# A change to a kernel

A Trainium2 kernel in raw Bass. Each change is traced through the code before it is run; then its result is given, and at the end why.

## The inputs

From the reference program:

~~~python
D_MODEL = 1024
BATCH = 1
SEQ = 512
DEPTH = 2
CHUNK = 64
NORM_EPS = 1e-6
CONV_K = 4
D_FF = 2816
N_MOD = 9
GDN_HEADS = 4
GDN_DK = 128
GDN_DV = 128
GDN_WIDTH = GDN_HEADS * GDN_DV
GDN_CONV_CH = 2 * GDN_HEADS * GDN_DK + GDN_WIDTH
MLA_HEADS = 4
MLA_Q_RANK = 384
MLA_KV_RANK = 256
MLA_NOPE = 128
MLA_ROPE = 64
MLA_DV = 128
MLA_WIDTH = MLA_HEADS * MLA_DV
ROPE_THETA = 10000.0
Q_BLOCK = 128
MIX_WIDTH = GDN_WIDTH + MLA_WIDTH
EVEN_SPLITS = (GDN_CONV_CH, GDN_WIDTH, GDN_HEADS, GDN_HEADS, MLA_Q_RANK, MLA_KV_RANK, MLA_ROPE)
EVEN_IN = GDN_CONV_CH + GDN_WIDTH + 2 * GDN_HEADS + MLA_Q_RANK + MLA_KV_RANK + MLA_ROPE
SSD_D_INNER = 2 * D_MODEL
SSD_HEADDIM = 64
SSD_HEADS = SSD_D_INNER // SSD_HEADDIM
SSD_GROUPS = 4
SSD_STATE = 128
SSD_CONV_CH = SSD_D_INNER + 2 * SSD_GROUPS * SSD_STATE
ODD_SPLITS = (SSD_D_INNER, SSD_CONV_CH, SSD_HEADS)
ODD_IN = SSD_D_INNER + SSD_CONV_CH + SSD_HEADS
N_EVEN = (DEPTH + 1) // 2
N_ODD = DEPTH // 2
~~~

The reference program's inputs, by name, type and shape:

~~~text
x: float32 [1, 512, 1024]
c: float32 [1, 1024]
positions: int32 [1, 512]
ada_w: float32 [2, 1024, 9216]
ada_b: float32 [2, 9216]
norm_g: float32 [2, 3, 1024]
ffn_w1: float32 [2, 2, 1024, 2816]
ffn_w3: float32 [2, 2, 1024, 2816]
ffn_w2: float32 [2, 2, 2816, 1024]
ev_w_in: float32 [1, 1024, 2760]
gdn_conv_w: float32 [1, 4, 1536]
gdn_A_log: float32 [1, 4]
gdn_dt_bias: float32 [1, 4]
gdn_norm_g: float32 [1, 128]
mla_q_norm_g: float32 [1, 384]
mla_w_uq: float32 [1, 384, 4, 192]
mla_kv_norm_g: float32 [1, 256]
mla_w_ukv: float32 [1, 256, 4, 256]
ev_w_out: float32 [1, 1024, 1024]
ssd_w_in: float32 [1, 1024, 5152]
ssd_conv_w: float32 [1, 4, 3072]
ssd_conv_b: float32 [1, 3072]
ssd_A_log: float32 [1, 32]
ssd_dt_bias: float32 [1, 32]
ssd_D: float32 [1, 32]
ssd_norm_g: float32 [1, 2048]
ssd_w_out: float32 [1, 2048, 1024]
final_g: float32 [1024]
~~~

## The kernel

This version passes the check below. Parts that the changes do not touch are left out, as marked.

~~~python
from contextlib import ExitStack
import numpy as np
import concourse.bass as bass
from concourse import mybir
F32 = mybir.dt.float32
F32R = mybir.dt.float32r
BF16 = mybir.dt.bfloat16
I32 = mybir.dt.int32
U8 = mybir.dt.uint8
ALU = mybir.AluOpType
ACT = mybir.ActivationFunctionType
AX_X = mybir.AxisListType.X
P = 128
D = 1024
SEQ = 512
DEPTH = 2
D_FF = 2816
EPS = 1e-6
KT = D // P
FT = D_FF // P
CH = 128
NB = SEQ // CH
HEADS = 4
GDN_TILES = 3 * HEADS
EV_FIRST = 1 + 3 + 2 + 1
EV_TILES = EV_FIRST + GDN_TILES + HEADS
MLA_RANKS = (384, 256)
SSD_H = 32
SSD_G = 4
SSD_XT = 16
SSD_CONV = SSD_XT + 2 * SSD_G
OD_TILES = 1 + SSD_CONV + SSD_XT
RAW, HL = 4, 2
BIG_NEG = -3.0e38
LEVELS = [1, 2, 4, 8, 16, 32, 64]
PI = float(np.float32(3.1415925))
ROUND = 12582912.0
# ... lines 38 to 54 left out
ADA_COLS = 384
ADA_G = 3 * D // ADA_COLS
ADA_SLOTS = KT * ADA_COLS // SEQ
ADA_NORM = -(-2 * D // ADA_COLS)
ADA_AT = {"down0": (8, 4), "down1": (24, 2), "down2": (32, 4)}
# ... lines 60 to 65 left out
NVEC = _c
# ... lines 67 to 69 left out
MIDS = 44
NT0 = MIDS - KT
class Tally:
    def __init__(self, sem, n=0):
        self.sem, self.n, self.k = sem, n, 0
    def inc(self, ins):
        ins.then_inc(self.sem, 1)
        self.n = self.n + 1
        self.k += 1
    def enter(self, i, per):
        self.base, self.per, self.k0 = self.n, per, self.k
        self.n = self.base + i * per
    def leave(self, count):
        assert self.k - self.k0 == self.per, (self.k - self.k0, self.per)
        self.n = self.base + count * self.per
def one(ap):
    return ap.rearrange("p a n -> p (a n)")
def build(nc, src, out, dbg):
    ctx = ExitStack()
    with ctx:
        def sb(name, shape, dt=F32):
            return ctx.enter_context(nc.sbuf_tensor(name, shape, dt))
        def sem(name):
            return ctx.enter_context(nc.semaphore(name))
        with nc.sbuf_tensor("h_f", [P, 16, SEQ], F32) as h_f:
            pass
        with nc.sbuf_tensor("ada_w_sb", [P, 2, KT, ADA_COLS], F32) as ada_sb:
# ... lines 97 to 99 left out
        with nc.sbuf_tensor("mid_f", [P, MIDS, SEQ], F32) as mid:
            pass
        mid_hi = sb("mid_hi", [P, FT, SEQ], F32R)
        mid_lo = sb("mid_lo", [P, FT, SEQ], F32R)
        x = sb("x_sb", [P, KT, SEQ])
        raw = sb("weight_raw", [P, RAW, 11 * P])
        whi = sb("weight_hi", [P, HL, 11 * P], F32R)
        wlo = sb("weight_lo", [P, HL, 11 * P], F32R)
        ada_acc = sb("ada_acc", [P, 2, ADA_COLS])
        tmp = sb("tmp", [P, 2, SEQ])
        gate_s = sb("gate_s", [P, 2, SEQ])
        sq = sb("sq", [P, 2, SEQ])
        ssacc = sb("ssacc", [P, SEQ])
        rstd = sb("rstd", [P, SEQ])
        vec = sb("vec", [P, NVEC])
        mod = sb("mod", [P, 144])
        moda = sb("moda", [P, 48])
        cact = sb("cact", [P, KT])
        ident = sb("ident", [P, P])
        ones = sb("ones", [P, P])
        tri = sb("tri", [P, P])
        rot = sb("rot", [P, P])
        ident_b = sb("ident_b", [P, P], BF16)
        neg_b = sb("neg_b", [P, P], BF16)
        pos_b = sb("pos_b", [P, P], BF16)
        lvl = sb("lvl", [P, 2 * len(LEVELS), P], U8)
        qmask = sb("qmask", [P, P])
        pos = sb("pos", [P, SEQ], I32)
        small = sb("small", [P, 10, P])
        cols = sb("cols", [P, 16])
        hstate = sb("hstate", [P, NB - 1, SEQ])
        epsc = sb("epsc", [P, 4])
        pick = sb("pick", [96, 32], BF16)
        ps = [ctx.enter_context(nc.psum_tensor(f"bank{i}", [P, SEQ], F32)) for i in range(8)]
        const_in = sem("const_in"); vec_in = sem("vec_in"); x_in = sem("x_in"); stored = sem("stored"); dbg_out = sem("dbg_out")
        raw_full = [sem(f"raw_full{i}") for i in range(RAW)]
        hi_done = sem("weight_hi_done"); lo_done = sem("weight_lo_done")
        unit_done = sem("unit_done"); act_hi = sem("act_weight_hi")
        ada_full = [sem("ada_full0"), sem("ada_full1")]
        ada_first_full = [sem(f"ada_first_full{g}") for g in range(ADA_G)]
        ada_done = sem("ada_acc_done"); mod_sum = sem("mod_summed")
        consts = sem("consts_ready"); cact_done = sem("cact_done")
        x_ready = sem("x_ready"); sq_done = sem("sq_done"); ss_add = sem("ss_add"); ss_sum = sem("ss_summed")
        rstd_ready = sem("rstd_ready"); ln_ready = sem("ln_ready")
        ht_ready = sem("h_scaled"); hhi_done = sem("h_hi_done"); hlo_done = sem("h_lo_done")
        silu_done = sem("silu_done"); prod_done = sem("prod_done")
        midhi_done = sem("mid_hi_done"); midlo_done = sem("mid_lo_done")
        dve_step = sem("dve_step"); act_step = sem("act_step")
        out_ready = sem("out_ready")
        S = {}
        def named(*names):
            for n in names:
                S[n] = sem(n)
        named("evin_free", "evsilu", "z_silu", "gate_a", "l2sq", "l2ln", "l2sum", "l2r", "l2done", "ba_t", "ba_sb", "ba_e", "g_done",
              "gc_ps", "gc_sb", "gcrow_ps", "gcrow_sb", "glast_ps", "gcols", "gcols2",
# ... lines 155 to 165 left out
        def vcol(name, i=0):
            return vec[:, VEC[name] + i:VEC[name] + i + 1]
        block = ctx.enter_context(nc.Block())
        def used(u):
            return u + 1 + HL
        def x_at(n, m):
            return KT * n + m + 1
        def ss_at(n, m):
            return KT * n + m + 1 + 2
        def gd(name):
            i = ["beta", "g", "gc", "nbeta", "nbe", "ke", "egl", "ngc", "eg", "glast", "z", "t0", "t1", "t2", "t3",
                 "t4", "t5"].index(name)
            return small[:, i // 8, (i % 8) * 16:(i % 8) * 16 + 16]
        def sd(name):
            return small[:, ["dt", "da", "acs", "nacs", "de", "cd", "t0", "t1", "t2", "t3"].index(name), :]
# ... lines 181 to 183 left out
        lvl_in = h_f[:, 12:16, :].rearrange("p a n -> p (a n)")[:, 0:2 * len(LEVELS) * P].bitcast(I32)
        def ada_first(g):
            slot = ADA_SLOTS * g if g <= ADA_NORM else 16
            return mid[:, slot:slot + ADA_SLOTS, :].rearrange("p a n -> p (a n)").rearrange("p (k n) -> p k n", k=KT)
        def norm_t(kt):
            return mid[:, NT0 + kt, :]
        def xde_at(q):
            return rstd[:, :] if q % 2 == 0 else acc_flat
        def hst(g, b):
            return h_f[:, 8 + 3 * (g % 2) + b - 1, :]
        def xtok(g, b):
            return h_f[:, 4 * (g % 2) + b, :]
        def g_at(h):
            return gate_s[:, h % 4, :] if h % 4 < 2 else h_f[:, 12 + h % 4, :]
# ... lines 198 to 204 left out
        def aux_bank(n):
            return ps[3 if n % 2 == 0 else 7]
        def state_no(g, b):
            return 3 * g + b
        def chunk(b):
            return slice(b * CH, (b + 1) * CH)
        NQ = len(LEVELS) * HEADS
        inv_seq = [(lv, h) for lv in range(len(LEVELS)) for h in range(HEADS)]
        def lat_hi(q):
            return mid_hi[:, LAT_HI + q, :]
        def lat_lo(q):
            return mid_lo[:, CQ0 + q - FT, :]
        sine, cosine, rope_t = hstate[:, 0, :], hstate[:, 1, :], hstate[:, 2, :]
        att_seq = [(h, b) for h in range(HEADS) for b in range(NB)]
        NA = len(att_seq)
        PIECES = [(kind, b) for b in range(NB) for kind in ("old", "new", "out") if b or kind != "old"]
# ... lines 221 to 223 left out
        def pj_ready(t):
            u, v = PHASES["uq"][0], PHASES["ukv"][0]
            if t < 6:
                return (unit_done, used(u + t // 2)) if t % 2 else (S["pj_ps"], t // 2 + 1)
            if t < 10:
                return (unit_done, used(v)) if t == 9 else (S["pj_ps"], t - 6 + 4)
            return (unit_done, used(v + 1)) if t == 13 else (S["pj_ps"], t - 10 + 7)
        @block.sync
        def _(sp):
            def unit(u, w_ap, nk):
                u0, di = u
                s = u0 % RAW
                sp.wait_ge(lo_done, u0 + di + 1)
                sp.dma_start(raw[:, s, 0:nk * P], w_ap).then_inc(raw_full[s], 16)
            def run(name, w, f=None, extra=None):
                u0, n, nk = PHASES[name]
                n4 = n // 4 if n >= 8 else 0
                def at(j):
                    a = w[f] if f is not None else w
                    return a[bass.ds(j, 1), :, :].rearrange("a p n -> (a p) n")
                if n4:
                    with sp.Fori(0, n4) as i:
                        for j in range(4):
                            unit((u0 + j, i * 4), at(i * 4 + j), nk)
# ... lines 248 to 251 left out
            def ada(g0, gi):
                sp.wait_ge(ada_done, g0 + gi + 1)
                sp.dma_start(ada_sb[:, g0 % 2, :, :],
                             src["ada"][bass.ds(g0 + gi, 1), :, :].rearrange("a p (k n) -> (a p) k n", k=KT)
                             ).then_inc(ada_full[g0 % 2], 16)
            def ada_extra(name):
                g0, per = ADA_AT[name]
                u0 = PHASES[name][0]
                def extra(i, j):
                    if j == 1:
                        sp.wait_ge(unit_done, used(u0 - 1))
                    if j in (1, 3):
                        h = per // 2
                        for q in range(h):
                            ada(g0 + (j // 2) * h + q, i * per)
                return extra
            def ada_start(g):
                sp.dma_start(ada_first(g), src["ada"][g].rearrange("p (k n) -> p k n", k=KT)).then_inc(ada_first_full[g], 16)
            for g in range(ADA_NORM):
                ada_start(g)
            u0, n, nk = PHASES["up0"]
            for j in range(4):
                sp.dma_start(raw[:, j, 0:nk * P], src["up"][0, j]).then_inc(raw_full[j], 16)
            sp.wait_ge(ada_done, ADA_NORM + 2)
            sp.wait_ge(hlo_done, KT)
            for g in range(ADA_NORM, ADA_G):
                ada_start(g)
            with sp.Fori(1, n // 4) as i:
                for j in range(4):
                    unit((u0 + j, i * 4), src["up"][0][bass.ds(i * 4 + j, 1), :, :].rearrange("a p n -> (a p) n"), nk)
            run("down0", src["down"], 0, ada_extra("down0"))
            run("ev_in", src["ev_in"])
            run("uq", src["uq"])
            run("ukv", src["ukv"])
            run("ev_out", src["ev_out"])
            run("up1", src["up"], 1)
            run("down1", src["down"], 1, ada_extra("down1"))
            run("up2", src["up"], 2)
            run("down2", src["down"], 2, ada_extra("down2"))
            run("od_in", src["od_in"])
            run("od_out", src["od_out"])
            run("up3", src["up"], 3)
            run("down3", src["down"], 3)
            for kt in range(KT):
                sp.wait_ge(out_ready, kt + 1)
                sp.dma_start(out[kt], mid[:, kt, :]).then_inc(stored, 16)
            sp.wait_ge(stored, 16 * KT)
        @block.gpsimd
        def _(pool):
            pool.sem_inc(lo_done, RAW)
            def unit(u0, di, nk, a0, p0):
                s, h = u0 % RAW, u0 % HL
                if a0 is None:
                    pool.wait_ge(raw_full[s], (u0 // RAW + 1) * 16 + di * (16 // RAW))
                    pool.wait_ge(unit_done, u0 + di + 1)
                    pool.tensor_tensor(whi[:, h, 0:nk * P], raw[:, s, 0:nk * P], ones[:, 0:1].to_broadcast([P, nk * P]),
                                       ALU.mult).then_inc(hi_done, 1)
                    pool.wait_ge(hi_done, p0 + di + 1)
                else:
                    pool.wait_ge(act_hi, a0 + di + 1)
                pool.tensor_tensor(wlo[:, h, 0:nk * P], raw[:, s, 0:nk * P], whi[:, h, 0:nk * P].bitcast(F32),
                                   ALU.subtract).then_inc(lo_done, 1)
            def ssd_core():
                pool.wait_ge(S["cb_sb"], SSD_G)
                def add(j):
                    g, t = divmod(j, 4)
                    pool.wait_ge(S["ysq"], j + 1)
                    if t:
                        if t > 1:
                            pool.wait_ge(S["yss"], 3 * g + t - 1)
                        acc = mid[:, SZ0 + 4 * g, :]
                        pool.tensor_tensor(acc, acc, mid[:, SZ0 + j, :], ALU.add).then_inc(S["yss"], 1)
                for j in range(SSD_XT):
                    for h in (2 * j, 2 * j + 1):
                        pool.wait_ge(S["L_sb"], h + 1)
                        if h >= 4:
                            pool.wait_ge(S["yd_ps"], h - 3)
                        pool.tensor_tensor(g_at(h), tmp[:, h % 2, :], mid[:, B0 + h // 8, :], ALU.mult).then_inc(S["G_sb"], 1)
                    if j >= 2:
                        add(j - 2)
                add(SSD_XT - 2)
                add(SSD_XT - 1)
            for name, (u0, n, nk) in PHASES.items():
                n4 = n // 4 if n >= 8 else 0
                a0, p0 = HI_AT[name]
                def at(j, di):
                    unit(u0 + j, di, nk, None if a0 is None else a0 + j, None if p0 is None else p0 + j)
                first = 0
                if name == "od_out":
                    at(0, 0)
                    at(1, 0)
                    ssd_core()
                    at(2, 0)
                    at(3, 0)
                    first = 1
                if n4:
                    with pool.Fori(first, n4) as i:
                        for j in range(4):
                            at(j, i * 4)
                for j in range(4 * n4, n):
                    at(j, 0)
        @block.tensor
        def _(pe):
            mm = pe.matmul
            pe.sem_inc(unit_done, HL)
            pe.sem_inc(mod_sum, 2)
            pe.wait_ge(consts, 1)
            def split_ready(u0, di):
                pe.wait_ge(lo_done, u0 + di + 1 + RAW)
            def passes(bank, u0, k, hi, lo, start, stop, w_at=None):
                s = u0 % HL
                c = slice(k * P, (k + 1) * P) if w_at is None else w_at
                mm(bank, wlo[:, s, c], hi, start=start, stop=False)
                mm(bank, whi[:, s, c], lo, start=False, stop=False)
                return mm(bank, whi[:, s, c], hi, start=False, stop=stop)
            def first_pair(u0, n):
                for w in range(2):
                    split_ready(u0 + w, 0)
                for k in range(KT):
                    c = slice(k * P, (k + 1) * P)
                    pe.wait_ge(hhi_done, KT * n + k + 1)
                    for w in range(2):
# ... lines 374 to 380 left out
            def ffn_up(f):
                u0, n, nk = PHASES[f"up{f}"]
                q0 = FT * f
                def body(i, first):
                    for t in range(2):
                        pe.wait_ge(prod_done, q0 + i * 2 + t + 1)
                        if first and t == 0:
                            first_pair(u0, {0: 0, 1: 2, 2: 3, 3: 5}[f])
                            continue
                        for w in range(2):
                            uu = u0 + 2 * t + w
                            split_ready(uu, i * 4)
                            for k in range(KT):
                                last = passes(ps[2 * t + w][:, :], uu, k, h_hi[:, k, :], h_lo[:, k, :], k == 0, k == KT - 1)
                            last.then_inc(unit_done, 1)
                body(0, True)
                with pe.Fori(1, n // 4) as i:
                    body(i, False)
            def mod_group(g0, gi):
                pe.wait_ge(ada_done, g0 + gi + 1 + 2)
                for c in range(3):
                    last = mm(ps[6][:, bass.ds(3 * g0 + c + gi * 3, 1)],
                              ada_acc[:, g0 % 2, c * P:(c + 1) * P], ones[:, 0:1], start=True, stop=True)
                last.then_inc(mod_sum, 1)
            def ffn_down(f):
                name = f"down{f}"
                u0, n, nk = PHASES[name]
                nv = {0: 1, 1: 3, 2: 4, 3: 6}[f]
                def body(i, first):
                    for t in range(2):
                        pe.wait_ge(x_ready, x_at(nv, 0) + i * 2 + t - 2)
                        for w in range(2):
                            uu = u0 + 2 * t + w
                            split_ready(uu, i * 4)
                            if first and t == 0:
                                pe.wait_ge(midlo_done, FT * f + 11 * (w + 1))
                            for k in range(11):
                                kk = 11 * w + k
                                last = passes(ps[4 + t][:, :], uu, k, mid_hi[:, kk, :], mid_lo[:, kk, :], kk == 0, kk == 21)
                            last.then_inc(unit_done, 1)
                        if name in ADA_AT:
                            g0, per = ADA_AT[name]
                            for q in range(per // 2):
                                mod_group(g0 + t * (per // 2) + q, i * per)
                body(0, True)
                with pe.Fori(1, n // 4) as i:
                    body(i, False)
            def norm_sum(n):
                pe.wait_ge(ss_add, ss_at(n, KT - 1))
                mm(ps[7][:, :], ones[:, :], ssacc[:, :], start=True, stop=True).then_inc(ss_sum, 1)
            for m in range(KT):
                pe.wait_ge(sq_done, m + 1)
                mm(ps[7][:, :], ones[:, :], sq[:, m % 2, :], start=m == 0, stop=m == KT - 1).then_inc(ss_add, 1)
            for g in range(ADA_NORM):
                mod_group(g, 0)
            ffn_up(0)
            for g in range(ADA_NORM, ADA_G):
                mod_group(g, 0)
            ffn_down(0)
            norm_sum(1)
            u0, n, nk = PHASES["ev_in"]
            def proj_tile(u0, j, di, bank, free, freed):
                pe.wait_ge(free, freed + di + 1)
                split_ready(u0 + j, di)
                for k in range(KT):
                    last = passes(ps[bank][:, :], u0 + j, k, h_hi[:, k, :], h_lo[:, k, :], k == 0, k == KT - 1)
                last.then_inc(unit_done, 1)
            def latent_sum(a, nt):
                for t in range(nt):
                    q = 3 * a + t
                    pe.wait_ge(S["rsq"], q + 1)
                    if q >= 3:
                        pe.wait_ge(S["rln"], 1)
                    mm(ps[6][:, :], ones[:, :], sq[:, q % 2, :], start=t == 0, stop=t == nt - 1).then_inc(S["rsum"], 1)
            pe.wait_ge(S["evin_free"], 2)
            first_pair(u0, 1)
# ... lines 457 to 460 left out
            for b in range(NB):
                last = pe.transpose(ps[7][:, 8 * b:8 * b + 8], rows[0:8, b * CH:(b + 1) * CH], ident[0:8, 0:8])
            last.then_inc(S["ba_t"], 1)
            latent_sum(1, 2)
# ... lines 465 to 467 left out
            def l2_sums(t0):
                for t in range(t0, t0 + 4):
                    pe.wait_ge(S["l2sq"], t + 1)
                    if t >= 4:
                        pe.wait_ge(S["l2ln"], t - 3)
                    mm(ps[4 + t % 4][:, :], ones[:, :], mid[:, L2 + t, :], start=True, stop=True).then_inc(S["l2sum"], 1)
            pe.wait_ge(S["g_done"], 1)
            mm(ps[4][:, 0:16], tri[:, :], gd("g"), start=True, stop=True).then_inc(S["gc_ps"], 1)
            for k in range(HEADS):
                j = EV_FIRST + GDN_TILES + k
# ... lines 478 to 494 left out
            def pj_bank():
                if tile >= 4:
                    pe.wait_ge(S["pj_free"], tile - 3)
                else:
                    pe.wait_ge(S["l2ln"], 5 + tile)
                return ps[4 + tile % 4][:, :]
# ... lines 501 to 536 left out
            for h in range(HEADS):
# ... lines 538 to 561 left out
                if h < 3:
                    if h:
                        pe.wait_ge(S["rope"], h)
                    mm(ps[7][:, :], rot[:, :], mid[:, (QPE0, QPE0 + 1, KPE)[h], :], start=True, stop=True).then_inc(S["rot_ps"], 1)
            pe.wait_ge(S["hd_free"], 4 * HEADS)
            pe.wait_ge(S["hd_exp"], 3 * HEADS)
            def inv_y(q):
                lv, h = inv_seq[q]
                pe.wait_ge(S["inv_up"], q + 1)
                if q >= 2:
                    pe.wait_ge(S["y_sb"], q - 1)
                for b in range(NB):
                    tok = chunk(b)
                    last = mm(ps[q % 2][:, tok], h_f[:, 0 + h, tok], mid[:, MT0 + h, tok], start=True, stop=True)
                last.then_inc(S["y_ps"], 1)
# ... lines 577 to 596 left out
            def scan_piece(kind, b):
# ... lines 598 to 621 left out
                elif kind == "sums":
                    for h in (b, b + 1):
                        pe.wait_ge(S["osq"], h + 1)
                        if h >= 2:
                            pe.wait_ge(S["oln"], h - 1)
                        mm(ps[h % 2][:, :], ones[:, :], mid[:, Q0 + h, :], start=True, stop=True).then_inc(S["osum"], 1)
            def att_scores(q):
                h, b = att_seq[q]
                nk = (b + 1) * CH
                tok = chunk(b)
                half = slice(64 * (h % 2), 64 * (h % 2) + 64)
                if q >= 2:
                    pe.wait_ge(S["sc_exp"], q - 1)
                bank = ps[2 + q % 2][:, 0:nk]
                mm(bank, mid[:, QN0 + h, tok], mid[:, KN0 + h, 0:nk], start=True, stop=False)
                mm(bank, mid[half, QPE0 + h // 2, tok], mid[half, KPE, 0:nk], start=False, stop=True).then_inc(S["sc_ps"], 1)
            def att_turn(q):
                h, b = att_seq[q]
                pe.wait_ge(S["sc_norm"], q + 1)
                if q >= 2:
                    pe.wait_ge(S["pt_sb"], q - 1)
                for kb in range(b + 1):
                    last = pe.transpose(ps[4 + q % 2][:, chunk(kb)], probs[q % 2][:, chunk(kb)], ident[:, :])
                last.then_inc(S["pt_ps"], 1)
            def att_values(q):
                h, b = att_seq[q]
                pe.wait_ge(S["pt_sb"], q + 1)
                if b == 0 and h >= 2:
                    pe.wait_ge(S["av_lo"], h - 1)
                for kb in range(b + 1):
                    last = mm(ps[6 + h % 2][:, chunk(b)], mid[:, VM0 + kb, h * P:(h + 1) * P], probs_t[q % 2][:, chunk(kb)],
                              start=kb == 0, stop=kb == b)
                last.then_inc(S["av_ps"], 1)
# ... lines 655 to 691 left out
            def before_core(k):
                if k == 1:
                    pe.wait_ge(S["da_sb"], 1)
                    mm(ps[5][:, 0:P], tri[:, :], sd("da"), start=True, stop=True).then_inc(S["acs_ps"], 1)
                elif k == 2:
                    pe.wait_ge(S["acs_sb"], 1)
# ... lines 698 to 701 left out
                    last.then_inc(S["acr_ps"], 1)
                    mm(ps[7][:, 0:P], ident[:, P - 1:P].to_broadcast([P, P]), sd("acs"), start=True, stop=True).then_inc(S["acl_ps"], 1)
                elif 4 <= k < 4 + NB - 1:
                    b = k - 4
# ... lines 706 to 732 left out
            def ssd_L(h):
                if h >= 2:
                    pe.wait_ge(S["L_sb"], h - 1)
                mm(ps[h % 2][:, :], pick[:, h:h + 1].to_broadcast([96, P]), decay_rows, start=True, stop=False)
                mm(ps[h % 2][:, :], ident_b[:, :], neg_b[:, :].unsqueeze(1).to_broadcast([P, NB, P]), start=False, stop=True
                   ).then_inc(S["L_ps"], 1)
            def ssd_E(j):
                if j:
                    pe.wait_ge(S["E_sb"], j)
                if j % 4 == 0 and j > 4:
                    pe.wait_ge(S["yln"], j // 4 - 1)
                for par in range(2):
                    last = mm(ps[2][64 * par:64 * par + 64, CH:SEQ], pick[:, 2 * j + par:2 * j + par + 1].to_broadcast([96, 64]),
                              decay_rows[:, CH:SEQ], start=True, stop=True)
                last.then_inc(S["E_ps"], 1)
            def aux(n):
                kind, g, b = aux_all[n]
                if n >= 2:
                    pe.wait_ge(S["aux_sb"], n - 1)
                if kind == "tok":
                    for t in range(4):
                        last = pe.transpose(aux_bank(n)[:, t * P:(t + 1) * P], mid[:, 4 * g + t, chunk(b)], ident[:, :])
                else:
                    pe.wait_ge(S["xde"], state_no(g, b) + 1)
                    last = mm(aux_bank(n)[:, :], mid[:, MIDS - 4 + b, g * P:(g + 1) * P], xde_at(state_no(g, b)), start=True, stop=True)
                last.then_inc(S["aux_ps"], 1)
# ... lines 759 to 776 left out
            def group_sum(g):
                pe.wait_ge(S["yss"], 3 * g + 3)
                pe.wait_ge(S["E_sb"], min(4 * g + 8, SSD_XT))
                mm(ps[2][:, :], ones[:, :], mid[:, SZ0 + 4 * g, :], start=True, stop=True).then_inc(S["ysum"], 1)
            ssd_L(0)
            ssd_L(1)
# ... lines 783 to 806 left out
                    split_ready(uu, 0)
                    for k in range(8):
                        kk = 8 * w + k
                        if m == 0:
                            pe.wait_ge(S["ylo"], kk + 1)
                        last = passes(ps[4 + m % 2][:, :], uu, k, mid_hi[:, kk, :], mid_lo[:, kk, :], kk == 0, kk == 15)
                    last.then_inc(unit_done, 1)
            norm_sum(5)
            ffn_up(3)
            ffn_down(3)
            norm_sum(6)
        @block.scalar
        def _(act):
            fn = act.activation
            step = Tally(act_step)
            act.dma_start(vec[:, :], src["vec"]).then_inc(vec_in, 16)
            for d, a in ((ident[:, :], src["ident"]), (ones[:, :], src["ones"]),
                         (tri[:, :], src["tri"]), (rot[:, :], src["rot"]), (qmask[:, :], src["qmask"]),
                         (tmp[:, 0, 0:P], src["neg"]), (tmp[:, 0, P:2 * P], src["pos_mask"]),
                         (lvl_in, src["lvl"])):
                act.dma_start(d, a).then_inc(const_in, 16)
            act.dma_start(pos[:, :], src["positions"].to_broadcast([P, SEQ])).then_inc(const_in, 16)
            for kt in range(KT):
                act.dma_start(x[:, kt, :], src["x"][kt]).then_inc(x_in, 16)
            act.wait_ge(vec_in, 16)
            fn(cact[:, :], vec[:, VEC["c"]:VEC["c"] + KT], ACT.Silu).then_inc(cact_done, 1)
            act.wait_ge(x_in, 16 * KT)
            def squares(n, m, dm):
                act.wait_ge(x_ready, x_at(n, m) + dm)
                act.wait_ge(ss_add, KT * n + m + 1 + dm)
                fn(sq[:, m % 2, :], x[:, bass.ds(m + dm, 1), :].rearrange("p a n -> p (a n)"), ACT.Square
                   ).then_inc(sq_done, 1)
            def inv_root(dst, bank, n_mean, read, ready, count):
                fn(dst, bank, ACT.Ln, bias=epsc[:, 0:1], scale=1.0 / n_mean).then_inc(read, 1)
                act.wait_ge(read, count)
                fn(dst, dst, ACT.Exp, scale=-0.5).then_inc(ready, 1)
            def norm(n):
                if n:
                    act.wait_ge(ss_sum, n)
                else:
                    act.wait_ge(ss_add, ss_at(0, KT - 1))
                inv_root(rstd[:, :], ps[7][:, :], D, ln_ready, rstd_ready, n + 1)
                if n < 6:
                    for kt in range(KT):
                        act.wait_ge(ht_ready, KT * n + kt + 1)
                        fn(h_hi[:, kt, :], norm_t(kt), ACT.Identity,
                           bias=mod[:, 24 * n + kt:24 * n + kt + 1]).then_inc(hhi_done, 1)
            def weight_hi(name, j, di=0):
                u0, n, nk = PHASES[name]
                s = (u0 + j) % RAW
                act.wait_ge(raw_full[s], ((u0 + j) // RAW + 1) * 16 + di * (16 // RAW))
                act.wait_ge(unit_done, u0 + j + di + 1)
                act.copy(whi[:, (u0 + j) % HL, 0:nk * P], raw[:, s, 0:nk * P]).then_inc(act_hi, 1)
            def ffn_up(f):
                name = f"up{f}"
                u0, n, nk = PHASES[name]
                q0 = FT * f
                def body(i, ahead):
                    for t in range(2):
                        ahead(i, t, 0)
                        act.wait_ge(unit_done, used(u0 + 2 * t) + i * 4)
                        act.wait_ge(prod_done, q0 + t + 1 + i * 2)
                        fn(gate_s[:, t, :], ps[2 * t][:, :], ACT.Silu).then_inc(silu_done, 1)
                        ahead(i, t, 1)
                        act.wait_ge(prod_done, q0 + t + 3 + i * 2)
                        act.copy(one(mid_hi[:, bass.ds(i * 2 + t, 1), :]), tmp[:, t, :]).then_inc(midhi_done, 1)
                with act.Fori(0, n // 4 - 1) as i:
                    body(i, lambda i, t, w: weight_hi(name, 2 * t + w + 2, i * 4))
                last = n // 4 - 1
                body(last, lambda i, t, w: weight_hi(name, n - 2 + w) if t == 0 else weight_hi(f"down{f}", w))
            def first_hi(following, w):
                if following:
                    weight_hi(following, w)
            def ffn_down(f, nv, following):
                name = f"down{f}"
                with act.Fori(0, KT // 2 - 1) as i:
                    for t in range(2):
                        weight_hi(name, 2 * t + 2, i * 4)
                        weight_hi(name, 2 * t + 3, i * 4)
                        squares(nv, t, i * 2)
                weight_hi(name, 14)
                weight_hi(name, 15)
                squares(nv, KT - 2, 0)
                first_hi(following, 0)
                squares(nv, KT - 1, 0)
                first_hi(following, 1)
# ... lines 893 to 918 left out
            fn(gd("t2"), gd("t0"), ACT.Exp, scale=-1.0).then_inc(S["gate_a"], 1)
            fn(cols[:, 0:4], vec[:, VEC["g_alog"]:VEC["g_alog"] + 4], ACT.Exp).then_inc(S["gate_a"], 1)
            with act.Fori(0, 3) as i:
                for j in range(4):
# ... lines 923 to 928 left out
            for t in range(8):
                act.wait_ge(S["l2sum"], t + 1)
                fn(mid[:, L2 + t, :], ps[4 + t % 4][:, :], ACT.Ln, bias=epsc[:, 0:1]).then_inc(S["l2ln"], 1)
            for t in range(8):
                act.wait_ge(S["l2ln"], t + 1)
                fn(mid[:, L2 + t, :], mid[:, L2 + t, :], ACT.Exp, scale=-0.5,
                   bias=epsc[:, 1:2] if t < HEADS else epsc[:, 2:3]).then_inc(S["l2r"], 1)
            act.wait_ge(S["gcols"], 1)
            fn(gd("ke"), gd("t0"), ACT.Exp).then_inc(S["gate_a"], 1)
# ... lines 938 to 944 left out
            for h in range(HEADS):
# ... lines 946 to 955 left out
                last.then_inc(S["hd_exp"], 1)
                fn(tmp[:, h % 2, :], ps[2][:, :], ACT.Exp).then_inc(S["hd_exp"], 1)
            for q in range(NQ):
                act.wait_ge(S["y_ps"], q + 1)
                act.copy(h_f[:, 8 + q % HEADS, :], ps[q % 2][:, :]).then_inc(S["y_sb"], 1)
            scale = float((P + 64) ** -0.5)
            def scan_piece(kind, b):
                if kind == "new":
                    act.wait_ge(S["vn_ps"], b + 1)
                    if b:
                        act.wait_ge(S["o_ps"], b)
                    act.copy(tmp[:, 1, :], ps[0][:, :]).then_inc(S["vn_sb"], 1)
                elif kind == "out":
                    act.wait_ge(S["o_ps"], b + 1)
# ... lines 970 to 975 left out
                elif kind == "sums":
                    for h in (b, b + 1):
                        act.wait_ge(S["osum"], h + 1)
                        fn(mid[:, K0 + h, :], ps[h % 2][:, :], ACT.Ln, bias=epsc[:, 0:1], scale=1.0 / P).then_inc(S["oln"], 1)
                    if b:
                        for h in range(HEADS):
# ... lines 982 to 1027 left out
            fn(sd("t2"), sd("t1"), ACT.Exp, scale=-1.0).then_inc(S["dt_a"], 1)
            fn(sd("t3")[:, 0:SSD_H], vec[:, VEC["s_alog"]:VEC["s_alog"] + SSD_H], ACT.Exp).then_inc(S["dt_a"], 1)
            for k in range(SSD_XT):
                n_odd = 1 + SSD_CONV + k
# ... lines 1032 to 1041 left out
            def ssd_L(h):
                act.wait_ge(S["L_ps"], h + 1)
                if h >= 2:
                    act.wait_ge(S["G_sb"], h - 1)
                for b in range(NB):
                    c = SSD_H * b + h
                    last = fn(tmp[:, h % 2, chunk(b)], ps[h % 2][:, chunk(b)], ACT.Exp, bias=sd("nacs")[:, c:c + 1])
                last.then_inc(S["L_sb"], 1)
            def ssd_E(j):
                act.wait_ge(S["E_ps"], j + 1)
                if j >= 2:
                    act.wait_ge(S["y_done"], j - 1)
                fn(sq[:, j % 2, CH:SEQ], ps[2][:, CH:SEQ], ACT.Exp).then_inc(S["E_sb"], 1)
            def ssd_square(j):
                act.wait_ge(S["y_done"], j + 1)
                fn(mid[:, SZ0 + j, :], mid[:, j, :], ACT.Square).then_inc(S["ysq"], 1)
            def group_root(g):
                act.wait_ge(S["ysum"], g + 1)
                inv_root(mid[:, SZ0 + 4 * g + 1, :], ps[2][:, :], 4 * P, S["yln"], S["yrr"], g + 1)
# ... lines 1061 to 1082 left out
            first_hi("up3", 1)
            norm(5)
            ffn_up(3)
            ffn_down(3, 6, None)
            norm(6)
        @block.vector
        def _(dve):
            tt, ts, stt = dve.tensor_tensor, dve.tensor_scalar, dve.scalar_tensor_tensor
            step = Tally(dve_step)
            def own(ins):
                step.inc(ins)
                dve.wait_ge(step.sem, step.n)
            for sm, k in ((x_ready, KT), (ada_done, 2), (ss_add, 2), (prod_done, 2), (S["evin_free"], 4),
                          (S["odin_free"], 4)):
                dve.sem_inc(sm, k)
            dve.memset(epsc[:, 0:1], EPS)
            dve.memset(epsc[:, 1:2], float(-0.5 * np.log(128.0)))
            dve.memset(epsc[:, 2:3], 0.0)
            dve.wait_ge(const_in, 16 * 9)
            dve.tensor_copy(ident_b[:, :], ident[:, :])
            dve.tensor_copy(neg_b[:, :], tmp[:, 0, 0:P])
            dve.tensor_copy(pos_b[:, :], tmp[:, 0, P:2 * P])
            dve.tensor_copy(lvl[:, :, :].rearrange("p a n -> p (a n)"), lvl_in)
            own(tt(hstate[0:96, 0, 0:32], ident[0:96, 0:32], ident[0:96, 32:64], ALU.add))
            own(tt(pick[:, :], hstate[0:96, 0, 0:32], ident[0:96, 64:96], ALU.add))
            own(dve.memset(ssacc[:, :], 0.0))
            dve.sem_inc(consts, 1)
            def add_square(n, m, dm):
                dve.wait_ge(sq_done, KT * n + m + 1 + dm)
                dve.wait_ge(ss_add, KT * n + m + 2 + dm)
                tt(ssacc[:, :], ssacc[:, :], sq[:, m % 2, :], ALU.add).then_inc(ss_add, 1)
            def ada_group(g0, gi):
                s = g0 % 2
                if g0 < ADA_G:
                    dve.wait_ge(ada_first_full[g0], 16)
                    w = ada_first(g0)
                else:
                    dve.wait_ge(ada_full[s], 16 * ((g0 - ADA_G) // 2 + 1) + gi * 8)
                    w = ada_sb[:, s, :, :]
                dve.wait_ge(mod_sum, g0 + 1 + gi)
                acc = ada_acc[:, s, :]
                own(ts(acc, w[:, 0, :], cact[:, 0:1], None, ALU.mult))
                for k in range(1, KT):
                    ins = stt(out=acc, in0=w[:, k, :], scalar=cact[:, k:k + 1], in1=acc, op0=ALU.mult, op1=ALU.add)
                    if k < KT - 1:
                        own(ins)
                ins.then_inc(ada_done, 1)
            def take_mod(s, last):
                dve.wait_ge(mod_sum, ADA_G * (last + 1) + 2)
                c = slice(24 * s, 24 * s + 24)
                b0 = VEC["ada_b"] + 24 * s
                own(tt(mod[:, c], ps[6][:, c], vec[:, b0:b0 + 24], ALU.add))
                g0 = VEC["norm_g"] + KT * s
                own(stt(out=moda[:, KT * s:KT * s + KT], in0=mod[:, 24 * s + 8:24 * s + 16], scalar=1.0,
                        in1=vec[:, g0:g0 + KT], op0=ALU.add, op1=ALU.mult))
                if s not in (0, 1, 4):
                    g = mod[:, 24 * s + 16:24 * s + 24]
                    own(ts(g, g, 0.5, None, ALU.mult))
            def residual(nv, bank, m, dm):
                xm = one(x[:, bass.ds(m + dm, 1), :])
                g0 = 24 * (nv - 1) + 16 + m
                stt(out=xm, in0=bank, scalar=mod[:, bass.ds(g0 + dm, 1)], in1=xm, op0=ALU.mult, op1=ALU.add
                    ).then_inc(x_ready, 1)
# ... lines 1146 to 1159 left out
            def ffn_up(f, between=()):
                u0, n, nk = PHASES[f"up{f}"]
                q0 = FT * f
                def body(i):
                    for t in range(2):
                        dve.wait_ge(silu_done, q0 + t + 1 + i * 2)
                        dve.wait_ge(unit_done, used(u0 + 2 * t + 1) + i * 4)
                        tt(tmp[:, t, :], gate_s[:, t, :], ps[2 * t + 1][:, :], ALU.mult).then_inc(prod_done, 1)
                        dve.wait_ge(midhi_done, q0 + t + 1 + i * 2)
                        k = bass.ds(i * 2 + t, 1)
                        tt(one(mid_lo[:, k, :]), tmp[:, t, :], one(mid_hi[:, k, :]).bitcast(F32), ALU.subtract
                           ).then_inc(midlo_done, 1)
                        dve.wait_ge(midlo_done, q0 + t + 1 + i * 2)
                for i, work in enumerate(between):
                    body(i)
                    work()
                with dve.Fori(len(between), n // 4) as i:
                    body(i)
            def ffn_down(f):
                name = f"down{f}"
                u0 = PHASES[name][0]
                nv = {0: 1, 1: 3, 2: 4, 3: 6}[f]
                if nv > 1:
                    dve.wait_ge(ss_sum, nv - 1)
                own(dve.memset(ssacc[:, :], 0.0))
                g0, per = ADA_AT.get(name, (0, 0))
                with dve.Fori(0, KT // 2) as i:
                    step.enter(i, per * (KT - 1))
                    for t in range(2):
                        for q in range(per // 2):
                            ada_group(g0 + t * (per // 2) + q, i * per)
                        dve.wait_ge(unit_done, used(u0 + 2 * t + 1) + i * 4)
                        residual(nv, ps[4 + t][:, :], t, i * 2)
                        add_square(nv, t, i * 2)
                    step.leave(KT // 2)
                made = {"down0": (1, 2), "down1": (3,), "down2": (4, 5)}.get(name, ())
                for s in made:
                    take_mod(s, made[-1])
            def conv(bank, t, tile, w, n_tiles, bias):
                def tap(j):
                    return vec[:, bass.ds(VEC[w] + j * n_tiles + tile, 1)]
                own(ts(t, bank, tap(3), None if bias is None else vec[:, bass.ds(VEC[bias] + tile, 1)],
                       ALU.mult, ALU.add) if bias is not None else ts(t, bank, tap(3), None, ALU.mult))
                for j in (2, 1, 0):
                    d = 3 - j
                    ins = stt(out=t[:, d:SEQ], in0=bank[:, 0:SEQ - d], scalar=tap(j), in1=t[:, d:SEQ],
                              op0=ALU.mult, op1=ALU.add)
                    if j:
                        own(ins)
                return ins
            def split_rows(bank, n, done):
                part = [slice(r, r + n) for r in (0, 32, 64)]
                own(dve.memset(decay_rows, 0.0))
                for r in part:
                    own(dve.tensor_copy(decay_rows[r, :], bank[r, :]))
                for r in part[1:]:
                    own(tt(sq[r, 0, :], bank[r, :], decay_rows[r, :], ALU.subtract))
                    own(dve.tensor_copy(decay_rows[r, :], sq[r, 0, :]))
                r = part[2]
                own(tt(sq[r, 0, :], sq[r, 0, :], decay_rows[r, :], ALU.subtract))
                dve.tensor_copy(decay_rows[r, :], sq[r, 0, :]).then_inc(done, 1)
            def softplus(dst, z, u, a, b, c, m):
                own(ts(a, u, 2.0, None, ALU.add))
                own(dve.reciprocal(b, a))
                own(tt(a, u, b, ALU.mult))
                own(tt(b, a, a, ALU.mult))
                own(ts(c, b, 1.0 / 15, None, ALU.mult))
                for k in (13, 11, 9, 7, 5, 3):
                    own(stt(out=c, in0=c, scalar=1.0 / k, in1=b, op0=ALU.add, op1=ALU.mult))
                own(stt(out=c, in0=c, scalar=1.0, in1=a, op0=ALU.add, op1=ALU.mult))
                own(ts(m, z, 0.0, None, ALU.max))
                own(stt(out=dst, in0=c, scalar=2.0, in1=m, op0=ALU.mult, op1=ALU.add))
            dve.wait_ge(cact_done, 1)
            dve.wait_ge(vec_in, 16)
            for g in range(ADA_NORM):
                ada_group(g, 0)
            dve.wait_ge(mod_sum, ADA_NORM + 2)
            own(tt(mod[:, 0:16], ps[6][:, 0:16], vec[:, VEC["ada_b"]:VEC["ada_b"] + 16], ALU.add))
            own(stt(out=moda[:, 0:KT], in0=mod[:, 8:16], scalar=1.0, in1=vec[:, VEC["norm_g"]:VEC["norm_g"] + KT],
                    op0=ALU.add, op1=ALU.mult))
            norm(0)
            ang, k = rope_t, mid[:, MIDS - 1, :]
            c1 = 6.28125
            c2 = 4059.0 / 2097152
            c3 = 2 * np.pi - c1 - c2
            def trig(a):
                if a == 0:
                    own(dve.tensor_copy(ang, pos[:, :]))
                    own(ts(ang, ang, vcol("inv_freq"), None, ALU.mult))
                r = (sine, cosine)[a]
                own(ts(k, ang, float(1 / (2 * np.pi)), 0.25 * a, ALU.mult, ALU.add))
                own(ts(k, k, ROUND, None, ALU.add))
                own(ts(k, k, ROUND, None, ALU.subtract))
                own(stt(out=r, in0=k, scalar=-c1, in1=ang, op0=ALU.mult, op1=ALU.add))
                own(stt(out=r, in0=k, scalar=-c2, in1=r, op0=ALU.mult, op1=ALU.add))
                own(stt(out=r, in0=k, scalar=float(-c3), in1=r, op0=ALU.mult, op1=ALU.add))
                own(ts(r, r, float(np.pi / 2) * a, None, ALU.add))
                ts(r, r, PI, -PI, ALU.min, ALU.max).then_inc(S["trig_d"], 1)
            ffn_up(0, [lambda: trig(0), lambda: trig(1), lambda: ada_group(ADA_NORM, 0), lambda: ada_group(ADA_NORM + 1, 0)])
            dve.wait_ge(mod_sum, ADA_G + 2)
            own(tt(mod[:, 16:24], ps[6][:, 16:24], vec[:, VEC["ada_b"] + 16:VEC["ada_b"] + 24], ALU.add))
            own(ts(mod[:, 16:24], mod[:, 16:24], 0.5, None, ALU.mult))
            ffn_down(0)
# ... lines 1263 to 1281 left out
            def g4(ap):
                return ap.rearrange("p (b n) -> p b n", n=HEADS)
            def per_head(ap, n=HEADS):
                return ap.unsqueeze(1).to_broadcast([P, NB, n])
# ... lines 1286 to 1350 left out
            def blocks(ap):
                return ap.rearrange("p (b n) -> p b n", b=NB)
# ... lines 1353 to 1455 left out
            def s32(ap):
                return ap.rearrange("p (b n) -> p b n", n=SSD_H)
# ... lines 1458 to 1474 left out
            def heads8(ap):
                return ap.rearrange("p (r n) -> p r n", r=8)
            def by_head(ap):
                return ap.unsqueeze(2).to_broadcast([P, 8, 64])
            def xde(n):
                kind, g, b = aux_all[n]
                if kind == "state":
                    q, c = state_no(g, b), 32 * b + 8 * g
                    if q >= 2:
                        dve.wait_ge(S["aux_ps"], aux_all.index(("state", (q - 2) // 3, (q - 2) % 3)) + 1)
                    tt(heads8(xde_at(q)), heads8(xtok(g, b)), by_head(sd("de")[:, c:c + 8]), ALU.mult).then_inc(S["xde"], 1)
# ... lines 1486 to 1527 left out
            def y_low(q):
                dve.wait_ge(S["yhi"], q + 1)
                tt(mid_lo[:, q, :], h_f[:, q, :], mid_hi[:, q, :].bitcast(F32), ALU.subtract).then_inc(S["ylo"], 1)
# ... lines 1531 to 1549 left out
def kernel(**inputs):
    import concourse.bacc as bacc
    from concourse.bass_utils import run_bass_kernel_spmd as run
    def tiles(w):
        k, m = w.shape
        return np.ascontiguousarray(w.reshape(k // P, P, m // P, P).transpose(2, 1, 0, 3)).reshape(m // P, P, k)
    def cols(v):
        return v.reshape(-1, P).T
    def everywhere(v):
        return np.broadcast_to(v.reshape(1, -1), (P, v.size))
# ... lines 1560 to 1580 left out
    vec = np.concatenate([
        cols(a["c"]), cols(a["ada_b"]), cols(a["norm_g"]), cols(a["final_g"]), cols(a["gdn_conv_w"]), cols(a["gdn_norm_g"]),
        cols(a["mla_q_norm_g"]), cols(a["mla_kv_norm_g"]), cols(a["ssd_conv_w"]), cols(a["ssd_conv_b"]),
        cols(np.repeat(a["ssd_D"][0], 64)), cols(a["ssd_norm_g"]), everywhere(a["gdn_A_log"]), everywhere(a["gdn_dt_bias"]),
        everywhere(a["ssd_A_log"]), everywhere(a["ssd_dt_bias"]), freq[i % 32].reshape(P, 1)], 1)
    assert vec.shape[1] == NVEC
    rot = np.zeros((P, P), f32)
# ... lines 1588 to 1592 left out
    lvl = []
# ... lines 1594 to 1610 left out
    src = {k[3:]: nc.dram_tensor(k, v.shape, mybir.dt.from_np(v.dtype), kind="ExternalInput").ap() for k, v in arrays.items()}
    out = nc.dram_tensor("out", (KT, P, SEQ), F32, kind="ExternalOutput").ap()
# ... lines 1613 to 1616 left out
~~~

## The check

Each version is built for the chip and then run in the instruction-level simulator with its race detector on. The run must end, and the outputs must be finite and agree with the reference within bounds. A version can fail by a data race, a semaphore race, a deadlock, NaN or inf, wrong values, a read of memory that it has not written, or a refusal by the build. The simulator fills memory that was never written with NaN and refuses most reads of bytes that still belong to an earlier tile.

## Change 1, to the kernel above

~~~diff
--- before.py
+++ after.py
@@ -131,7 +131,7 @@
         epsc = sb("epsc", [P, 4])
         pick = sb("pick", [96, 32], BF16)
         ps = [ctx.enter_context(nc.psum_tensor(f"bank{i}", [P, SEQ], F32)) for i in range(8)]
-        const_in = sem("const_in"); vec_in = sem("vec_in"); x_in = sem("x_in"); stored = sem("stored"); dbg_out = sem("dbg_out")
+        const_in = sem("const_in"); vec_in = sem("vec_in"); eps_ready = sem("eps_ready"); ones_in = sem("ones_in"); x_in = sem("x_in"); stored = sem("stored"); dbg_out = sem("dbg_out")
         raw_full = [sem(f"raw_full{i}") for i in range(RAW)]
         hi_done = sem("weight_hi_done"); lo_done = sem("weight_lo_done")
         unit_done = sem("unit_done"); act_hi = sem("act_weight_hi")
@@ -267,6 +267,8 @@
                 return extra
             def ada_start(g):
                 sp.dma_start(ada_first(g), src["ada"][g].rearrange("p (k n) -> p k n", k=KT)).then_inc(ada_first_full[g], 16)
+            sp.dma_start(vec[:, :], src["vec"]).then_inc(vec_in, 16)
+            sp.dma_start(ones[:, :], src["ones"]).then_inc(ones_in, 16)
             for g in range(ADA_NORM):
                 ada_start(g)
             u0, n, nk = PHASES["up0"]
@@ -298,6 +300,7 @@
             sp.wait_ge(stored, 16 * KT)
         @block.gpsimd
         def _(pool):
+            pool.wait_ge(ones_in, 16)
             pool.sem_inc(lo_done, RAW)
             def unit(u0, di, nk, a0, p0):
                 s, h = u0 % RAW, u0 % HL
@@ -355,7 +358,7 @@
             mm = pe.matmul
             pe.sem_inc(unit_done, HL)
             pe.sem_inc(mod_sum, 2)
-            pe.wait_ge(consts, 1)
+            pe.wait_ge(ones_in, 16)
             def split_ready(u0, di):
                 pe.wait_ge(lo_done, u0 + di + 1 + RAW)
             def passes(bank, u0, k, hi, lo, start, stop, w_at=None):
@@ -434,6 +437,7 @@
             for g in range(ADA_NORM):
                 mod_group(g, 0)
             ffn_up(0)
+            pe.wait_ge(consts, 1)
             for g in range(ADA_NORM, ADA_G):
                 mod_group(g, 0)
             ffn_down(0)
@@ -819,16 +823,14 @@
         def _(act):
             fn = act.activation
             step = Tally(act_step)
-            act.dma_start(vec[:, :], src["vec"]).then_inc(vec_in, 16)
-            for d, a in ((ident[:, :], src["ident"]), (ones[:, :], src["ones"]),
-                         (tri[:, :], src["tri"]), (rot[:, :], src["rot"]), (qmask[:, :], src["qmask"]),
-                         (tmp[:, 0, 0:P], src["neg"]), (tmp[:, 0, P:2 * P], src["pos_mask"]),
-                         (lvl_in, src["lvl"])):
-                act.dma_start(d, a).then_inc(const_in, 16)
-            act.dma_start(pos[:, :], src["positions"].to_broadcast([P, SEQ])).then_inc(const_in, 16)
             for kt in range(KT):
                 act.dma_start(x[:, kt, :], src["x"][kt]).then_inc(x_in, 16)
+            for d, a in ((ident[:, :], src["ident"]), (tri[:, :], src["tri"]), (rot[:, :], src["rot"]), (qmask[:, :], src["qmask"]),
+                         (tmp[:, 0, 0:P], src["neg"]), (tmp[:, 0, P:2 * P], src["pos_mask"]), (lvl_in, src["lvl"]),
+                         (pos[:, :], src["positions"].to_broadcast([P, SEQ]))):
+                act.dma_start(d, a).then_inc(const_in, 16)
             act.wait_ge(vec_in, 16)
+            act.wait_ge(eps_ready, 1)
             fn(cact[:, :], vec[:, VEC["c"]:VEC["c"] + KT], ACT.Silu).then_inc(cact_done, 1)
             act.wait_ge(x_in, 16 * KT)
             def squares(n, m, dm):
@@ -1095,18 +1097,9 @@
             for sm, k in ((x_ready, KT), (ada_done, 2), (ss_add, 2), (prod_done, 2), (S["evin_free"], 4),
                           (S["odin_free"], 4)):
                 dve.sem_inc(sm, k)
-            dve.memset(epsc[:, 0:1], EPS)
-            dve.memset(epsc[:, 1:2], float(-0.5 * np.log(128.0)))
-            dve.memset(epsc[:, 2:3], 0.0)
-            dve.wait_ge(const_in, 16 * 9)
-            dve.tensor_copy(ident_b[:, :], ident[:, :])
-            dve.tensor_copy(neg_b[:, :], tmp[:, 0, 0:P])
-            dve.tensor_copy(pos_b[:, :], tmp[:, 0, P:2 * P])
-            dve.tensor_copy(lvl[:, :, :].rearrange("p a n -> p (a n)"), lvl_in)
-            own(tt(hstate[0:96, 0, 0:32], ident[0:96, 0:32], ident[0:96, 32:64], ALU.add))
-            own(tt(pick[:, :], hstate[0:96, 0, 0:32], ident[0:96, 64:96], ALU.add))
-            own(dve.memset(ssacc[:, :], 0.0))
-            dve.sem_inc(consts, 1)
+            own(dve.memset(epsc[:, 0:1], EPS))
+            own(dve.memset(epsc[:, 1:2], float(-0.5 * np.log(128.0))))
+            dve.memset(epsc[:, 2:3], 0.0).then_inc(eps_ready, 1)
             def add_square(n, m, dm):
                 dve.wait_ge(sq_done, KT * n + m + 1 + dm)
                 dve.wait_ge(ss_add, KT * n + m + 2 + dm)
@@ -1233,6 +1226,15 @@
             dve.wait_ge(vec_in, 16)
             for g in range(ADA_NORM):
                 ada_group(g, 0)
+            dve.wait_ge(const_in, 16 * 8)
+            dve.tensor_copy(ident_b[:, :], ident[:, :])
+            dve.tensor_copy(neg_b[:, :], tmp[:, 0, 0:P])
+            dve.tensor_copy(pos_b[:, :], tmp[:, 0, P:2 * P])
+            dve.tensor_copy(lvl[:, :, :].rearrange("p a n -> p (a n)"), lvl_in)
+            own(tt(hstate[0:96, 0, 0:32], ident[0:96, 0:32], ident[0:96, 32:64], ALU.add))
+            own(tt(pick[:, :], hstate[0:96, 0, 0:32], ident[0:96, 64:96], ALU.add))
+            own(dve.memset(ssacc[:, :], 0.0))
+            dve.sem_inc(consts, 1)
             dve.wait_ge(mod_sum, ADA_NORM + 2)
             own(tt(mod[:, 0:16], ps[6][:, 0:16], vec[:, VEC["ada_b"]:VEC["ada_b"] + 16], ALU.add))
             own(stt(out=moda[:, 0:KT], in0=mod[:, 8:16], scalar=1.0, in1=vec[:, VEC["norm_g"]:VEC["norm_g"] + KT],
~~~

### Trace

1. The diff, in order.
- Semaphores: adds `eps_ready` and `ones_in`.
- SP: issues the `vec` load (`vec_in`) and the `ones` load (`ones_in`) ahead of the six `ada_start` loads.
- Pool: `wait_ge(ones_in, 16)` goes before `sem_inc(lo_done, RAW)`.
- PE: the opening wait on `consts` becomes a wait on `ones_in`. `wait_ge(consts, 1)` reappears after `ffn_up(0)`.
- ACT: `x` loads come first, then eight loads on `const_in` (ident, tri, rot, qmask, the two halves of `tmp[:, 0, 0:256]`, `lvl_in`, pos). A wait on `eps_ready` is added.
- DVE head: three `epsc` memsets remain, two under `own`, the third incrementing `eps_ready`.
- DVE later: the constant block (`ident_b`, `neg_b`, `pos_b`, `lvl`, `pick`, `ssacc`, `consts`) now follows the six first `ada_group` calls and waits for `16 * 8`.

2. Counts. `const_in` used to receive eight loads from the tuple plus pos, which is 9. Removing `ones` and folding pos into the tuple leaves ident, tri, rot, qmask, neg, pos_mask, lvl, pos, which is 8 loads and 128 increments. `dve.wait_ge(const_in, 16 * 8)` needs all 128, so no partial arrival can satisfy it. `vec_in` and `ones_in` each get one DMA and are waited for at the full 16.

3. Who reads `ones` early? PE reads it in the eight square sums and in `mod_group`, after `pe.wait_ge(ones_in, 16)`. Pool reads `ones[:, 0:1]` only after its own wait. Both operands are ordered by the DMA's full count.

4. Who reads `vec` early? ACT's Silu comes after `act.wait_ge(vec_in, 16)`. DVE's `mod` sum comes after `dve.wait_ge(vec_in, 16)`. Moving the issuing queue to SP changes nothing, since both wait on completion.

5. `epsc`. ACT first uses it as the bias in `inv_root` during `norm(0)`. Formerly the PE wait on `consts` carried that order. Now `act.wait_ge(eps_ready, 1)` does. Are columns 0 and 1 covered, not just column 2? Each of those memsets is under `own`, so DVE waits for its completion before issuing the next. The increment of `eps_ready` sits on the third memset itself. All three columns are complete when ACT proceeds.

6. Semaphore race on `ss_add`: DVE adds 2 at its head, and PE adds 1 per square sum. The old `consts` wait put DVE's increment before PE's; that edge is gone. Can PE's increments meet a wait meant for DVE's? Trace m=0: ACT waits `x_ready` at 1 or more (seeded 8 by DVE) and `ss_add >= 1`. PE's first increment needs `sq_done >= 1`, which needs that ACT wait, which only DVE's seed can satisfy. So the seed precedes every PE increment. At m=1 ACT waits for 2; at m=2 for 3, which is seed plus matmul 0, so `sq[:, 0]` is free; at m=7 for 8. ACT's `norm(0)` waits `ss_at(0, 7)` = 10 = 2 + 8. The chain also gains `eps_ready`, which DVE raises after the seeds.

7. The other seeds. `ada_done` and `prod_done` are seeded and later raised in the printed code by DVE. `mod_sum` and `unit_done` belong to PE, `lo_done` to Pool. `evin_free` and `odin_free` are seeded before `eps_ready` and are first needed in later layers. `lo_done` is now seeded after `ones` arrives. SP's refills wait on it, and `split_ready` needs u0+5, so the seed merely arrives later.

8. Deadlock? DVE `ada_group(g)` waits `mod_sum >= g + 1`. g=0 and g=1 pass on the seed of 2; g=2 waits for 3, the first `mod_group`. PE gets there after eight square sums, which need ACT, which needs `vec_in`, `eps_ready` and `x_in >= 128`. DVE raised `eps_ready` before the groups, and DMA issues depend on nothing. g=5 waits for 6, after `mod_group(3)`. Then DVE waits for 128 on `const_in`, already issued by ACT, and raises `consts`. PE reaches `wait_ge(consts, 1)` after `ffn_up(0)`; that phase needs norm 0, which DVE performs after raising `consts`. No cycle.

9. Does PE read a constant before the delayed wait? The square sums and `mod_group` use `ones`, `sq` and `ada_acc`. Printed `ffn_up` uses `h_hi`, `h_lo`, `whi` and `wlo`. `first_pair` is partly left out, but its printed part waits on `hhi_done`. The first printed uses of `tri`, `rot`, `ident`, `ident_b` and `pick` all lie after `ffn_down(0)`, thus after `consts`.

10. Overwriting staged constants. `tmp[:, 0, 0:256]` stays occupied until DVE copies it. Is there an earlier writer of `tmp`? The first printed one is DVE's product in `ffn_up(0)`, after the copies on the same engine. `lvl_in` is in `h_f[:, 12:16]`, 1792 int32 values, 3.5 slots. The declarations sharing that space are partly left out. Even if `h_hi` and `h_lo` overlay it, ACT's `h_hi` writes wait for `ht_ready`, produced by DVE's `norm(0)`, which follows the `own` calls after the copy. `ada_sb` is first loaded at down0, after `unit_done`. The six `ada_first` loads take `mid` slots 0 to 35, apart from this area.

11. The six `ada_group` calls running before the block touch `mid`, `cact`, `ada_acc`: none is made by the constant block. `cact` is covered by `cact_done`. `pick`'s scratch `hstate[0:96, 0]` is reused by `trig` later on DVE. Moving the `ssacc` memset is harmless: `norm_sum(1)` is its first PE reader, and `ffn_down(0)` clears it again before accumulating.

12. Does `dve.sem_inc(consts, 1)` prove the copies complete? The Trainium skill's PSUM page warns that a sequencer increment is not a completion signal. Here the immediately preceding memset is under `own`, and its completion is waited for. The VectorE queue is strict FIFO per that page, and two further `own` operations stand between the copies and the memset. The copies are therefore behind completed later work. `pick` is itself under `own`.

13. PSUM. PE now writes `ps[7]` and `ps[6]` before DVE's block, but the block has no PSUM operand. ACT's Ln reads `ps[7]` after count 10 while PE uses `ps[6]`. DVE reads `ps[6]` after `mod_sum >= 8`, all six groups plus the seed; the next `mod_group` needs an `ada_group` that DVE issues later. No bank overlap.

14. Legality: no new compute operand form appears; the DMAs are moved copies on HWDGE queues. Two semaphores are added; the total cannot be formed because the name list is partly left out.

15. Weighing. The riskiest new access is ACT's bias read of `epsc` without the old `consts` chain, closed by `act.wait_ge(eps_ready, 1)` and the two `own` memsets. Next is the unordered-looking `ss_add` seed, closed by the `sq_done` chain. What remains is hidden readers of constants. The forecast is that the version passes.

Verdict before the run: it passes the check (chance of passing: 90 in 100).

### Result

The version passed the check.

## Why change 1 passed

A near version failed with a data race:

~~~text
RaceCondition: Single-core race (core 0)
READ(epsc) without proper synchronization with prior op WRITE(epsc) which is DVE instruction #1, but this READ is only synchronized with DVE instructions through #0.
Prior Instruction I-8999 : DVE Memset out=[dt.float32@epsc_set:[[4, 128], [1, 1]]] mode=Const constant=897988541 
Current Instruction I-7330 : ACT Activation wait:S[ss_add]>=10 out=[dt.float32@rstd_set:[[512, 128], [1, 512]]] in=[dt.float32@bank7_set:[[512, 128], [1, 512]], dt.float32@epsc_set:[[4, 128], [1, 1]], 0.0009765625, 0] func=ActivationFunctionType.Ln  update:S[ln_ready]++1
~~~

From that version to this one:

~~~diff
--- before.py
+++ after.py
@@ -132,5 +132,5 @@
         pick = sb("pick", [96, 32], BF16)
         ps = [ctx.enter_context(nc.psum_tensor(f"bank{i}", [P, SEQ], F32)) for i in range(8)]
-        const_in = sem("const_in"); vec_in = sem("vec_in"); ones_in = sem("ones_in"); x_in = sem("x_in"); stored = sem("stored"); dbg_out = sem("dbg_out")
+        const_in = sem("const_in"); vec_in = sem("vec_in"); eps_ready = sem("eps_ready"); ones_in = sem("ones_in"); x_in = sem("x_in"); stored = sem("stored"); dbg_out = sem("dbg_out")
         raw_full = [sem(f"raw_full{i}") for i in range(RAW)]
         hi_done = sem("weight_hi_done"); lo_done = sem("weight_lo_done")
@@ -831,4 +831,5 @@
                 act.dma_start(d, a).then_inc(const_in, 16)
             act.wait_ge(vec_in, 16)
+            act.wait_ge(eps_ready, 1)
             fn(cact[:, :], vec[:, VEC["c"]:VEC["c"] + KT], ACT.Silu).then_inc(cact_done, 1)
             act.wait_ge(x_in, 16 * KT)
@@ -1097,7 +1098,7 @@
                           (S["odin_free"], 4)):
                 dve.sem_inc(sm, k)
-            dve.memset(epsc[:, 0:1], EPS)
-            dve.memset(epsc[:, 1:2], float(-0.5 * np.log(128.0)))
-            dve.memset(epsc[:, 2:3], 0.0)
+            own(dve.memset(epsc[:, 0:1], EPS))
+            own(dve.memset(epsc[:, 1:2], float(-0.5 * np.log(128.0))))
+            dve.memset(epsc[:, 2:3], 0.0).then_inc(eps_ready, 1)
             def add_square(n, m, dm):
                 dve.wait_ge(sq_done, KT * n + m + 1 + dm)
~~~

The easiest thing to break was the order between DVE's `epsc` memsets and ACT's `fn(dst, bank, ACT.Ln, bias=epsc[:, 0:1], ...)` in `norm(0)`. In the kernel before the change, the memsets stood before `dve.sem_inc(consts, 1)`. PE waited at its head for `consts` before the square sums that raise `ss_add`, so ACT's wait at 10 inherited the order. The change moves PE's `consts` wait behind `ffn_up(0)`, which cuts that chain.

The near version had no replacement. Its message names the pair: ACT I-7330, waiting only for `S[ss_add]>=10`, reads `epsc`, and DVE Memset I-8999 writes it. ACT was synchronised with DVE only through instruction #0. DVE's `ss_add` seed of 2 is issued before the memsets, so the count of 10 (2 + 8 matmuls) says nothing about them.

Here `act.wait_ge(eps_ready, 1)` precedes all of ACT's activations. `eps_ready` rises on the completion of the third memset, and `own(...)` has DVE wait for the first two before it. All three columns are therefore covered.

The rule is that a read must be ordered after the completed write. It comes from the message. The PSUM page adds that engine-attached updates fire on instruction completion. What the near version would do on a chip is not run.

The trace in hindsight. The forecast was right. Step 5 decided it: it names `norm(0)` as the first reader, the old `consts` chain that was lost, and `eps_ready` with the two `own` memsets as its replacement. `ss_add` cannot carry the order, since its seed comes before the memsets. The counts hold on recount: 8 loads make 128, `ss_at(0, 7)` is 10, `mod_sum` is 2 + 6 = 8, and `lvl_in` is 1792 values.



Steps 9 and 10 rested partly on left-out lines: the rest of `first_pair`, DVE's `norm`, and the declarations that share `h_f`. The pass settles for the simulator that no hidden reader or overwrite of the constants races. It settles nothing about the chip.

To carry over. When a wait on a broad "constants ready" semaphore is moved later on one engine, list the other engines that inherited their order through it, and check that each small constant they read is still covered by a signal that follows the completion of every write.
